# A change to a kernel

A Trainium2 kernel in raw Bass. Each change is traced through the code before it is run; then its result is given, and at the end why.

## The inputs

From the reference program:

~~~python
D_MODEL = 1024
BATCH = 1
SEQ = 2048
DEPTH = 1
DEC_BATCH = 8
DEC_SEQ = 8
PAST_LEN = 8192
PAGE_SIZE = 128
PLE_DIM = 256
NORM_EPS = 1e-6
GLA_HEADS = 4
GLA_DK = D_MODEL // 2 // GLA_HEADS
GLA_DV = D_MODEL // GLA_HEADS
GLA_KEY = GLA_HEADS * GLA_DK
GLA_VAL = GLA_HEADS * GLA_DV
GLA_LOWRANK = 16
GLA_TAU = 16.0
GLA_CHUNK = 64
DIL_GROUPS = ((128, 1), (512, 4), (2048, 16))
DIL_HEADS = 4
DIL_HD = 128
DIL_WIDTH = DIL_HEADS * DIL_HD
DIL_QKV = len(DIL_GROUPS) * DIL_WIDTH
IN_SPLITS = (GLA_KEY, GLA_KEY, GLA_VAL, GLA_VAL, GLA_LOWRANK,
             DIL_QKV, DIL_QKV, DIL_QKV, DIL_WIDTH, D_MODEL, D_MODEL)
IN_WIDTH = sum(IN_SPLITS)
kernel_name = "gla_dilated_window_gated_hybrid_step"
_drawn_inputs = setup_inputs
def setup_inputs(seed: int = 0) -> dict:
    key = jax.random.key(seed)
    ks = jax.random.split(key, 24)
    f32 = jnp.float32
    nrm = lambda k, shape, sc: jax.random.normal(k, shape, f32) * sc
    buf_len = [min(w, PAST_LEN) for (w, _) in DIL_GROUPS]
    return {
        "x_prompt": nrm(ks[0], (BATCH, SEQ, D_MODEL), 1.0),
        "x_sample": nrm(ks[1], (DEC_BATCH, DEC_SEQ, D_MODEL), 1.0),
        "state_gla": nrm(ks[2], (DEPTH, DEC_BATCH, GLA_HEADS, GLA_DK, GLA_DV), 1.0),
        "cache_kv_w128": nrm(ks[3], (DEPTH, DEC_BATCH, buf_len[0], 2, DIL_HEADS, DIL_HD), 1.0),
        "cache_kv_w512": nrm(ks[4], (DEPTH, DEC_BATCH, buf_len[1], 2, DIL_HEADS, DIL_HD), 1.0),
        "cache_kv_w2048": nrm(ks[5], (DEPTH, DEC_BATCH, buf_len[2], 2, DIL_HEADS, DIL_HD), 1.0),
        "p_prompt": nrm(ks[6], (DEPTH, BATCH, SEQ, PLE_DIM), 1.0),
        "p_sample": nrm(ks[7], (DEPTH, DEC_BATCH, DEC_SEQ, PLE_DIM), 1.0),
        "g_pre": 1.0 + nrm(ks[8], (DEPTH, D_MODEL), 0.02),
        "g_post": 1.0 + nrm(ks[9], (DEPTH, D_MODEL), 0.02),
        "w_in": nrm(ks[10], (DEPTH, D_MODEL, IN_WIDTH), D_MODEL ** -0.5),
        "w_gla_lr": nrm(ks[11], (DEPTH, GLA_LOWRANK, GLA_KEY), GLA_LOWRANK ** -0.5),
        "b_gla_lr": nrm(ks[12], (DEPTH, GLA_KEY), 0.02),
        "g_gla_norm": 1.0 + nrm(ks[13], (DEPTH, GLA_VAL), 0.02),
        "w_gla_branch": nrm(ks[14], (DEPTH, GLA_VAL, D_MODEL), GLA_VAL ** -0.5),
        "w_dil_branch": nrm(ks[15], (DEPTH, DIL_WIDTH, D_MODEL), DIL_WIDTH ** -0.5),
        "w_out": nrm(ks[16], (DEPTH, D_MODEL, D_MODEL), D_MODEL ** -0.5),
        "w_ple_proj": nrm(ks[17], (DEPTH, PLE_DIM, D_MODEL), PLE_DIM ** -0.5),
        "w_ple_gate": nrm(ks[18], (DEPTH, D_MODEL, D_MODEL), D_MODEL ** -0.5),
    }
def setup_inputs(seed=0):
    import zlib
    import numpy as np
    out = dict(_drawn_inputs(seed))
    spreads = {}
    factors = {'g_post': 4.255, 'b_gla_lr': 6.569, 'g_gla_norm': 4.157}
    for name, (base, spread) in spreads.items():
        noise = np.random.default_rng([zlib.crc32(name.encode()), seed]).standard_normal(out[name].shape)
        drawn = base * np.exp(spread * noise) if base else spread * noise
        out[name] = __import__('jax').numpy.asarray(drawn.astype(out[name].dtype))
    for name, factor in factors.items():
        out[name] = (out[name] * factor).astype(out[name].dtype)
    return out
~~~

## The kernel

This version passes the check below. Parts that the changes do not touch are left out, as marked.

~~~python
from contextlib import ExitStack
import numpy as np
import concourse.bass as bass
from concourse import mybir
F32 = mybir.dt.float32
F16 = mybir.dt.float16
ALU = mybir.AluOpType
ACT = mybir.ActivationFunctionType
AX_X = mybir.AxisListType.X
P = 128
BANK = 512
D_MODEL = 1024
SEQ = 2048
DEC_BATCH = 8
DEC_SEQ = 8
SAMPLES = DEC_BATCH * DEC_SEQ
TOKENS = SEQ + SAMPLES
# ... lines 18 to 20 left out
HEADS = 4
GLA_DK = 128
GLA_DV = 256
GLA_KEY = HEADS * GLA_DK
GLA_VAL = HEADS * GLA_DV
LOWRANK = 16
GLA_TAU = 16.0
GLA_CHUNK = 64
HD = 128
# ... lines 30 to 38 left out
U_GQ = 0
U_GK = GLA_KEY
U_GV = 2 * GLA_KEY
# ... lines 42 to 48 left out
U_WIDTH = U_GB + D_MODEL
COLUMN_TILES = U_WIDTH // BANK
PIECE = 2
PIECES = K_TILES // PIECE
W_SCALE = 64.0
START = 1
def apart(eng):
    eng.nop(nofuse=True)
class Core:
    def __init__(self, nc):
        self.nc = nc
# ... lines 60 to 63 left out
    def bind(self, ctx, prefix=""):
        nc = self.nc
        sems = []
        ctx.callback(self.clear, sems)
        def sb(name, shape, dt=F32):
            return ctx.enter_context(nc.sbuf_tensor(prefix + name, shape, dt))
        def sem(name, start=START):
            sems.append(nc.alloc_semaphore(name=prefix + name))
            if start:
                nc.gpsimd.sem_inc(sems[-1], start)
            return sems[-1]
        def banks(name):
            return [ctx.enter_context(nc.psum_tensor(f"{prefix}{name}{b}", [P, BANK], F32)) for b in range(8)]
        return sb, sem, banks
def normalize_inputs(core, x_prompt, x_sample, g_pre, w_view, raw, raw_loaded, identity, xn_hi, xn_lo):
    nc = core.nc
    with ExitStack() as ctx:
        sb, sem, banks = core.bind(ctx)
# ... lines 82 to 96 left out
        scaled = sem("scaled")
# ... lines 98 to 105 left out
        def wait(eng, sem, n):
            if n > 0:
                eng.wait_ge(sem, START + n)
# ... lines 109 to 138 left out
        def _(act):
# ... lines 140 to 149 left out
            for i, (tiles, rows) in enumerate(GROUPS_X):
# ... lines 151 to 153 left out
                for k in range(K_TILES):
                    act.wait_ge(turned_ready, START + i * K_TILES + k + 1)
                    act.activation(xn_hi[:, k, i * BANK:i * BANK + n], turned[k][:, :n], ACT.Copy,
                                   scale=g[:, k:k + 1]).then_inc(hi_ready, 1)
        @block.vector
        def _(dve):
            def scale(i):
                tiles, rows = GROUPS_X[i]
                dve.wait_ge(rstd_ready, START + i + 1)
                for t in range(tiles):
                    dve.tensor_scalar(x[i % 2][:rows, t, :], x[i % 2][:rows, t, :], rstd[i % 2][:rows, t:t + 1], None,
                                      ALU.mult).then_inc(scaled, 1)
            scale(0)
            dve.wait_ge(g_loaded, START + 16)
            for i, (tiles, rows) in enumerate(GROUPS_X):
# ... lines 169 to 171 left out
                for k in range(K_TILES):
                    dve.wait_ge(hi_ready, START + i * K_TILES + k + 1)
                    dve.scalar_tensor_tensor(out=xn_lo[:, k, i * BANK:i * BANK + n], in0=turned[k][:, :n],
                                             scalar=g[:, k:k + 1], in1=xn_hi[:, k, i * BANK:i * BANK + n],
                                             op0=ALU.mult, op1=ALU.subtract).then_inc(lo_ready, 1)
        @block.tensor
        def _(pe):
            pe.wait_ge(ident_ready, START + 1)
            for i, (tiles, rows) in enumerate(GROUPS_X):
                pe.wait_ge(scaled, START + i * TILES + tiles)
                for k in range(K_TILES):
                    wait(pe, lo_ready, (i - 1) * K_TILES + k + 1)
                    for t in range(tiles):
                        last = pe.transpose(turned[k][:, t * P:t * P + rows], x[i % 2][:rows, t, k * P:(k + 1) * P],
                                            identity[:rows, :rows])
                    last.then_inc(turned_ready, 1)
def window_mask():
    i, j = np.arange(SPAN)[:, None], np.arange(SPAN)[None, :]
    before = np.where(j >= i, 0.0, MASKED)
    own = np.where(j <= i, 0.0, MASKED)
    return np.concatenate([before, own], axis=1).astype(np.float32)
# ... lines 193 to 198 stand in the diff
    return np.broadcast_to(row.reshape(1, -1), (P, HEADS * halves * C)).copy()
CACHE_BLOCKS = [(g, r) for g, (_, dil) in enumerate(WINDOWS) for r in range(min(dil, DEC_SEQ))]
N_CACHE = len(CACHE_BLOCKS)
N_BLOCKS = N_CACHE + 1
NEW_KEYS = GROUPS * DEC_SEQ
KEYS = N_CACHE * P + NEW_KEYS
QUAD = 32
PER_BANK = BANK // P
SCORE_BANKS = -(-N_BLOCKS // PER_BANK)
def sample_mask():
    mask = np.full((P, KEYS), MASKED, np.float32)
    for t in range(DEC_SEQ):
        one = np.full(KEYS, MASKED, np.float32)
# ... lines 212 to 215 left out
        for g, (window, dil) in enumerate(WINDOWS):
            back = t - np.arange(DEC_SEQ)
            one[N_CACHE * P + g * DEC_SEQ:][:DEC_SEQ][(back >= 0) & (back % dil == 0)] = 0.0
        mask[t::QUAD] = one
    return mask
SLOTS = 2
TILE_SLOTS = TOKEN_TILES * SLOTS
ORDER = ([U_GQ, U_GK, U_GV, U_GV + BANK]
         + [column + g * WIDTH for g in range(GROUPS) for column in (U_DQ, U_DK, U_DV)]
# ... lines 225 to 233 stand in the diff
CUT_SLOT, CUT_PERIOD = 170, 10
def wait(eng, sem, n):
    if n > 0:
        eng.wait_ge(sem, n)
class Stores:
    def __init__(self, sem):
        self.stored = [[sem(f"stored{e}{s}", start=0) for s in range(2)] for e in range(2)]
    def wait_tiles(self, eng, tiles):
        for e in range(2):
            for s in range(2):
                n = sum(1 for m in range(tiles * TOKEN_TILES) if m % 2 == e and m // 2 % 2 == s)
                wait(eng, self.stored[e][s], n * 16)
class Gla:
    def __init__(self, core, bind, bank, U, row0, C, halves, steps, period, state_in, state_out, L, w_lr, b_lr, causal, starts,
                 identity, OA, name):
        sb, sem = bind
        self.U, self.row0, self.C, self.halves, self.steps, self.period = U, row0, C, halves, steps, period
        self.state_in, self.state_out, self.L, self.w_lr, self.b_lr = state_in, state_out, L, w_lr, b_lr
        self.causal, self.starts, self.identity, self.OA = causal, starts, identity, OA
# ... lines 253 to 255 left out
        self.qk = [sb(f"qk{s}", [T, 2 * GLA_KEY]) for s in range(2)]
        self.v = [sb(f"v{s}", [T, GLA_VAL]) for s in range(2)]
        self.z = sb("z", wide)
        self.log_a = sb("log_a", wide)
        self.decay = sb("decay", wide)
        self.grow = sb("grow", wide)
        self.to_end = sb("to_end", wide)
        self.shrink, self.end_decay = self.decay, self.to_end
        self.q_in = [sb(f"q_in{s}", wide) for s in range(2)]
        self.k_inv = sb("k_inv", wide)
        self.k_end = sb("k_end", wide)
        self.q_late = sb("q_late", [P, HEADS, C])
        self.k_early = sb("k_early", [P, HEADS, C])
        self.carry = [sb(f"carry{s}", [P, HEADS]) for s in range(2)]
        self.att = [sb(f"att{s}", [T, HEADS, T]) for s in range(2)]
        self.k_endT = [sb(f"k_endT{s}", [T, HEADS, P]) for s in range(2)]
        self.o = [sb(f"o{s}", [T, GLA_VAL]) for s in range(2)]
        self.state = [sb(f"state{s}", [P, HEADS, GLA_DV]) for s in range(2)]
        self.new_state = [self.state[1], self.state[0]] if self.carried else [sb(f"new_state{s}", [P, HEADS, GLA_DV]) for s in range(2)]
        self.lowrank = sb("lowrank", [LOWRANK + 1, steps * T])
        self.decay_w = sb("decay_w", [LOWRANK + 1, GLA_KEY])
        self.causal_sb = sb("causal_sb", [T, HEADS, T])
        self.starts_sb = sb("starts_sb", [P, HEADS * T])
        self.Z = self.KE = bank[0]
        self.Q = self.ATT = bank[1]
        self.K = bank[2]
        self.S = [bank[2], bank[1]]
        self.O = [bank[3], bank[4]]
        def one(x):
            return sem(f"{name}_{x}", start=0)
        def two(x):
            return [one(f"{x}{s}") for s in range(2)]
        self.const_loaded = one("const_loaded")
        self.decay_loaded = one("decay_loaded")
        self.zeroed = one("zeroed")
        self.qk_loaded, self.v_loaded, self.state_loaded = two("qk_loaded"), two("v_loaded"), two("state_loaded")
        self.o_stored, self.state_stored = two("o_stored"), two("state_stored")
        self.z_made = one("z_made")
        self.qk_turned = one("qk_turned")
        self.z_abs_ready = one("z_abs_ready")
        self.z_exp_ready = one("z_exp_ready")
        self.z_log_ready = one("z_log_ready")
        self.log_a_ready = one("log_a_ready")
        self.decay_ready = one("decay_ready")
        self.to_end_ready = one("to_end_ready")
        self.grow_ready = one("grow_ready")
        self.end_ready = one("end_ready")
        self.shrink_ready = one("shrink_ready")
        self.crossing_ready = one("crossing_ready")
        self.scaled = one("scaled")
        self.att_made = one("att_made")
        self.k_end_turned = one("k_end_turned")
        self.att_kept = one("att_kept")
        self.k_end_kept = one("k_end_kept")
        self.products = one("products")
        self.state_ready = one("state_ready")
        self.o_made = one("o_made")
        self.o_kept = one("o_kept")
    def parts(self, r):
        p = self.period
        def step(offset):
            c, at = divmod(r - offset, p)
            return c if at == 0 and 0 <= c < self.steps else None
        return step(0), step(1), step(p - 1), step(p)
    def rows(self, c):
        return slice(self.row0 + c * self.T, self.row0 + (c + 1) * self.T)
    def flat(self, tile):
        return tile[:, :, :, :].rearrange("p h b c -> p (h b c)") if len(tile.shape) == 4 else tile[:, :, :].rearrange("p h c -> p (h c)")
    def part(self, bank, half):
        return bank[:, :HEADS * self.T].rearrange("p (h b c) -> p h b c", h=HEADS, b=self.halves)[:, :, half, :]
    def done(self, eng):
        n = self.steps
        wait(eng, self.state_ready, n)
        for s in range(2):
            wait(eng, self.o_stored[s], n // 2 * 16)
        if self.carried:
            wait(eng, self.state_stored[0], 16)
        else:
            for s in range(2):
                wait(eng, self.state_stored[s], n // 2 * 16)
    def load(self, q, c):
        s = c % 2
        wait(q, self.qk_turned, c - 1)
        q.dma_start(self.qk[s][:, :], self.U[self.rows(c), U_GQ:U_GQ + 2 * GLA_KEY]).then_inc(self.qk_loaded[s], 16)
        wait(q, self.o_made, c - 1)
        q.dma_start(self.v[s][:, :], self.U[self.rows(c), U_GV:U_GV + GLA_VAL]).then_inc(self.v_loaded[s], 16)
        if not self.carried:
            wait(q, self.state_ready, c - 1)
            q.dma_start(self.state[s][:, :, :], self.state_in[c].rearrange("h d e -> d h e")).then_inc(self.state_loaded[s], 16)
# ... lines 345 to 351 left out
    def queue(self, q, r):
# ... lines 353 to 357 left out
        c, at = divmod(r - 2 + p, p)
        if at == 0 and 1 <= c < self.steps:
            self.load(q, c)
        c, at = divmod(r - p - 1, p)
# ... lines 362 to 427 left out
    def scalar(self, act, r):
        decays, prepare, attend, finish = self.parts(r)
        T, flat = self.T, self.flat
# ... lines 431 to 459 left out
    def start(self, dve):
        for s in range(2):
            dve.memset(self.att[s][:, :, :], 0.0).then_inc(self.zeroed, 1)
        if self.carried:
            dve.memset(self.state[0][:, :, :], 0.0).then_inc(self.zeroed, 1)
        dve.wait_ge(self.zeroed, 3 if self.carried else 2)
        dve.wait_ge(self.const_loaded, 32)
    def vector(self, dve, r):
        decays, prepare, attend, finish = self.parts(r)
        T, C, halves, flat, part, wide = self.T, self.C, self.halves, self.flat, self.part, self.wide
# ... lines 470 to 478 left out
        if finish is not None:
# ... lines 480 to 491 left out
            last.then_inc(self.state_ready, 1)
        if decays is not None:
            c = decays
            dve.wait_ge(self.z_log_ready, c + 1)
            dve.scalar_tensor_tensor(out=flat(self.log_a), in0=self.Z[:, :HEADS * T], scalar=0.0, in1=flat(self.z),
                                     op0=ALU.min, op1=ALU.subtract).then_inc(self.log_a_ready, 1)
        if prepare is not None:
            c, s = prepare, prepare % 2
            grow, end_decay, decay, to_end = self.grow, self.end_decay, self.decay, self.to_end
            dve.wait_ge(self.log_a_ready, c + 1)
            dve.tensor_tensor_scan(flat(decay), self.starts_sb[:, :], flat(self.log_a), 0.0,
                                   ALU.mult, ALU.add).then_inc(self.decay_ready, 1)
            dve.wait_ge(self.decay_ready, c + 1)
            dve.tensor_tensor(to_end[:, :, :, :], decay[:, :, :, C - 1:C].to_broadcast(wide), decay[:, :, :, :],
                              ALU.subtract).then_inc(self.to_end_ready, 1)
            dve.wait_ge(self.qk_turned, c + 1)
            dve.wait_ge(self.grow_ready, c + 1)
            wait(dve, self.o_made, c - 1)
            wait(dve, self.att_made, c)
            wait(dve, self.k_end_turned, c)
            scale = GLA_DK ** -0.5
            if halves == 2:
                dve.scalar_tensor_tensor(out=self.q_late[:, :, :], in0=part(self.Q, 1), scalar=scale, in1=grow[:, :, 1, :],
                                         op0=ALU.mult, op1=ALU.mult).then_inc(self.crossing_ready, 1)
            dve.scalar_tensor_tensor(out=self.q_in[s][:, :, 0, :], in0=part(self.Q, 0), scalar=scale, in1=grow[:, :, 0, :],
                                     op0=ALU.mult, op1=ALU.mult)
            dve.wait_ge(self.end_ready, c + 1)
            dve.tensor_tensor(self.k_end[:, :, halves - 1, :], part(self.K, halves - 1), end_decay[:, :, halves - 1, :], ALU.mult)
            ends = [grow[:, :, b, C - 1:C] for b in range(halves)]
            if halves == 2:
                dve.tensor_tensor(self.k_early[:, :, :], part(self.K, 0), end_decay[:, :, 0, :], ALU.mult).then_inc(self.crossing_ready, 1)
                dve.wait_ge(self.crossing_ready, c * 2 + 2)
                dve.tensor_tensor(self.q_in[s][:, :, 1, :], self.q_late[:, :, :], ends[0].to_broadcast([P, HEADS, C]), ALU.mult)
                dve.tensor_tensor(self.k_end[:, :, 0, :], self.k_early[:, :, :], ends[1].to_broadcast([P, HEADS, C]), ALU.mult)
                dve.tensor_tensor(self.carry[s][:, :].unsqueeze(2), ends[0], ends[1], ALU.mult)
            else:
# ... lines 528 to 533 stand in the diff
        sb, sem = bind
        self.U, self.mask_in, self.identity, self.OG = U, mask_in, identity, OG
        self.q = [sb(f"q{s}", [P, BLOCKS, HD]) for s in range(2)]
        self.k = [sb(f"k{s}", [P, BLOCKS, HD]) for s in range(2)]
        self.v = [sb(f"v{s}", [P, BLOCKS, HD]) for s in range(2)]
        self.qT = [sb(f"qT{s}", [P, P]) for s in range(2)]
# ... lines 540 to 547 left out
        def one(x):
            return sem(f"win_{x}", start=0)
        self.mask_loaded = one("mask_loaded")
        self.qk_loaded = [one(f"qk_loaded{s}") for s in range(2)]
        self.v_loaded = [one(f"v_loaded{s}") for s in range(2)]
# ... lines 553 to 577 left out
    def load(self, q, g, h):
        s, n = h % 2, g * HEADS + h
        wait(q, self.turned, (n - 1) * BLOCKS)
        for tile, column in ((self.q, U_DQ), (self.k, U_DK)):
            at = column + g * WIDTH + h * HD
            for src, dst in self.pieces(self.U[0:SEQ, at:at + HD], tile[s][:, :, :], g):
                q.dma_start(dst, src).then_inc(self.qk_loaded[s], 16)
# ... lines 585 to 587 left out
        at = U_DV + g * WIDTH + h * HD
        for src, dst in self.pieces(self.U[0:SEQ, at:at + HD], self.v[s][:, :, :], g):
            q.dma_start(dst, src).then_inc(self.v_loaded[s], 16)
    def queue(self, q, g, r):
# ... lines 592 to 596 left out
        h, at = divmod(r - 6 + BLOCKS, BLOCKS)
# ... lines 598 to 600 left out
        h, at = divmod(r - 5 - BLOCKS, BLOCKS)
# ... lines 602 to 607 left out
    def done(self, eng):
        wait(eng, self.summed, GROUPS * self.STEPS)
        for h in range(HEADS - 2, HEADS):
            wait(eng, self.stored[h % 2], self.moved(GROUPS - 1, h, 1))
# ... lines 612 to 647 left out
    def scalar(self, act, g, r):
        if 0 <= r < self.STEPS:
            n, h, b, _, dil = self.at(g, r)
            act.wait_ge(self.turned, n + 1)
            wait(act, self.scored, n - 1)
            act.activation(self.qT[n % 2][:, :], self.TURN[:, 0:P], ACT.Copy)
            act.activation(self.kT[:, b, :], self.TURN[:, P:2 * P], ACT.Copy).then_inc(self.turned_kept, 1)
        if 2 <= r < self.STEPS + 2:
            n, h, b, a, _ = self.at(g, r - 2)
            act.wait_ge(self.top_ready, n + 1)
            wait(act, self.prob_turned, n - 1)
            result = self.result[h % 2]
            act.activation(self.prob[n % 2][:, a:, :], self.score[n % 2][:, a:, :], ACT.Exp, scale=SCALE,
                           bias=result[:, b, HD:HD + 1], accum_out=result[:, b, HD + 1:HD + 2]).then_inc(self.weighed, 1)
# ... lines 662 to 686 left out
class Samples:
    K_PIECES = [(0, 0, 1), (1, 0, 4), (2, 0, 4), (2, 4, 8)]
    def __init__(self, bind, bank, U, caches, mask_in, identity, OG):
        sb, sem = bind
        self.U, self.caches, self.mask_in, self.identity, self.OG = U, caches, mask_in, identity, OG
# ... lines 692 to 707 left out
        def one(x):
            return sem(f"sw_{x}", start=0)
        self.mask_loaded = one("mask_loaded")
        self.zeroed = one("zeroed")
        self.q_loaded = one("q_loaded")
        self.k_loaded = [one(f"k_loaded{p}") for p in range(len(self.K_PIECES) + 1)]
        self.v_loaded = one("v_loaded")
# ... lines 715 to 726 left out
        self.o_kept = one("o_kept")
        self.o_stored = [one(f"o_stored{s}") for s in range(2)]
# ... lines 729 to 744 left out
        rows = slice(SEQ + c * DEC_SEQ, SEQ + (c + 1) * DEC_SEQ)
        q.dma_start(self.q[:, :], self.U[rows, U_DQ:U_DQ + GROUPS * WIDTH]).then_inc(self.q_loaded, 16)
    def load_new(self, q, c, tile, column, sem):
        rows = slice(SEQ + c * DEC_SEQ, SEQ + (c + 1) * DEC_SEQ)
# ... lines 749 to 764 left out
    def queue(self, q, r):
        last = len(self.K_PIECES)
# ... lines 767 to 787 left out
    def done(self, eng):
        for s in range(2):
            wait(eng, self.o_stored[s], DEC_BATCH // 2 * HEADS * 16)
# ... lines 791 to 854 left out
    def scalar(self, act, r):
        c, u = divmod(r, SAMPLE_PERIOD)
        if not 0 <= c < DEC_BATCH:
            return
        for n in self.turned(u):
            act.wait_ge(self.k_turned, c * N_BLOCKS + n + 1)
            wait(act, self.block_scored, c * N_BLOCKS + n - 1)
            keys = P if n < N_CACHE else NEW_KEYS
            act.activation(self.kT[n % 2][:, :, :keys], self.KT[n % 2][:, :].rearrange("p (h k) -> p h k", h=HEADS)[:, :, :keys],
                           ACT.Copy).then_inc(self.k_kept, 1)
        if u == 8:
            act.wait_ge(self.top_ready, c + 1)
            result = self.result[c % 2]
            act.activation(self.prob[:, :], self.prob[:, :], ACT.Exp, scale=SCALE, bias=result[:, HD:HD + 1],
                           accum_out=result[:, HD + 1:HD + 2]).then_inc(self.weighed, 1)
    def start(self, dve):
        dve.memset(self.qT[:, :, :], 0.0).then_inc(self.zeroed, 1)
        dve.wait_ge(self.zeroed, 1)
        dve.wait_ge(self.mask_loaded, 16)
# ... lines 874 to 909 left out
class Cutter:
    def __init__(self, bind, weights, g_gla, cut_hi, cut_lo):
        sb, sem = bind
        self.g_gla, self.cut_hi, self.cut_lo = g_gla, cut_hi, cut_lo
        self.slices = [(name, w[0].rearrange("(k p) n -> p k n", p=P), k) for name, w in weights for k in range(w.shape[1] // P)]
        self.raw = sb("cut_raw", [P, D_MODEL])
        self.hi = sb("cut_hi", [P, D_MODEL], F16)
        self.lo = sb("cut_lo", [P, D_MODEL], F16)
        self.gains = sb("cut_gains", [P, GLA_VAL // P])
        def one(x):
            return sem(f"cut_{x}", start=0)
        self.gains_loaded = one("gains_loaded")
        self.gains_ready = one("gains_ready")
        self.loaded = one("loaded")
        self.hi_cut = one("hi_cut")
        self.lo_cut = one("lo_cut")
        self.stored = one("stored")
# ... lines 927 to 932 left out
    def queue(self, sp, r):
        i = self.at(r + 5)
        if i is not None:
            wait(sp, self.lo_cut, i)
            _, view, k = self.slices[i]
            sp.dma_start(self.raw[:, :], view[:, k, :]).then_inc(self.loaded, 16)
        i = self.at(r - 1)
        if i is not None:
            sp.wait_ge(self.lo_cut, i + 1)
            sp.dma_start(self.cut_hi[:, i, :], self.hi[:, :]).then_inc(self.stored, 16)
            sp.dma_start(self.cut_lo[:, i, :], self.lo[:, :]).then_inc(self.stored, 16)
    def done(self, eng):
        wait(eng, self.stored, 32 * len(self.slices))
    def scalar(self, act, r):
        i = self.at(r)
        if i is not None:
            if i == 0:
                act.wait_ge(self.gains_ready, 1)
            act.wait_ge(self.loaded, 16 * (i + 1))
            wait(act, self.stored, 32 * i)
            act.activation(self.hi[:, :], self.raw[:, :], ACT.Copy, scale=self.gain(i)).then_inc(self.hi_cut, 1)
    def vector(self, dve, r):
        i = self.at(r)
        if i is not None:
            dve.wait_ge(self.hi_cut, i + 1)
            dve.scalar_tensor_tensor(out=self.lo[:, :], in0=self.raw[:, :], scalar=self.gain(i), in1=self.hi[:, :],
                                     op0=ALU.mult, op1=ALU.subtract).then_inc(self.lo_cut, 1)
    def start(self, pool):
        with pool.bass.allow_non_contiguous_dma(reason="gains, once"):
            pool.dma_start(self.gains[:, :], self.g_gla[0].rearrange("(k p) -> p k", p=P)).then_inc(self.gains_loaded, 16)
        pool.wait_ge(self.gains_loaded, 16)
        pool.tensor_scalar(self.gains[:, :], self.gains[:, :], W_SCALE, None, ALU.mult).then_inc(self.gains_ready, 1)
def project_and_attend(core, a, w_view, raw, raw_loaded, xn_hi, xn_lo, U, L, OG, OA, cut_hi, cut_lo, weights, identity, outs):
    nc = core.nc
    state_prompt, state_sample = outs[2:4]
    kv_prompt, kv_sample = outs[4:7], outs[7:10]
    caches = [a["cache_kv_w128"], a["cache_kv_w512"], a["cache_kv_w2048"]]
    with ExitStack() as ctx:
        sb, sem, banks = core.bind(ctx)
# ... lines 972 to 974 left out
        bank = banks("out")
        out, side = bank[0:3], bank[3:8]
        with ExitStack() as region:
            samples = Samples((core.bind(region)[0], sem), side, U, caches, a["sample_mask"], identity, OG)
        with ExitStack() as region:
            cutter = Cutter((core.bind(region)[0], sem), weights, a["g_gla_norm"], cut_hi, cut_lo)
            with ExitStack() as part:
                early = core.bind(part)[0]
                glr = early("glr", [P, K_TILES, LOWRANK])
                glr_hi = early("glr_hi", [P, K_TILES, LOWRANK], F16)
                glr_lo = early("glr_lo", [P, K_TILES, LOWRANK], F16)
                lowrank = early("lowrank", [LOWRANK + 1, TOKENS])
                empty = early("empty", [SAMPLES, (GROUPS - 1) * HEADS, HD + 2])
            with ExitStack() as part:
# ... lines 989 to 997 stand in the diff
        stored = stores.stored
        glr_loaded = sem("glr_loaded", start=0)
        lowrank_stored = sem("lowrank_stored", start=0)
        ones_ready = sem("ones_ready", start=0)
        empty_ready = sem("empty_ready", start=0)
        empty_stored = sem("empty_stored", start=0)
# ... lines 1004 to 1072 left out
        def _(pool):
# ... lines 1074 to 1091 left out
            for q in range(ALL_SLOTS):
# ... lines 1093 to 1098 left out
                done = (n - 1 - GLA_TILES) // 3
# ... lines 1100 to 1113 left out
        def cut_lo_piece(dve, i):
            n, p = divmod(i, PIECES)
            part = slice(p * PIECE, (p + 1) * PIECE)
# ... lines 1117 to 1147 left out
        def _(dve):
            dve.wait_ge(glr_loaded, 16)
            dve.wait_ge(glr_cut, 1)
            dve.scalar_tensor_tensor(out=glr_lo[:, :, :], in0=glr[:, :, :], scalar=W_SCALE, in1=glr_hi[:, :, :],
                                     op0=ALU.mult, op1=ALU.subtract).then_inc(glr_cut, 1)
# ... lines 1153 to 1155 left out
            for c in range(LOWRANK_CHUNKS):
                n = min(BANK, TOKENS - c * BANK)
                dve.wait_ge(glr_made, c + 1)
                dve.tensor_scalar(lowrank[0:LOWRANK, c * BANK:c * BANK + n], bank[c][0:LOWRANK, :n], 1.0 / W_SCALE, None,
                                  ALU.mult).then_inc(glr_kept, 1)
            for q in range(ALL_SLOTS):
                m, half = divmod(q, SLOTS)
                n, t = divmod(m, TOKEN_TILES)
                if n < COLUMN_TILES:
# ... lines 1165 to 1167 left out
                    if half == 1 and m % 2 == 1:
                        move_out(dve, m, lambda o, x: dve.tensor_scalar(o, x, 1.0 / W_SCALE, None, ALU.mult))
                cutter.vector(dve, q - CUT_SLOT)
                if q == GLA_SLOT - 1:
                    dve.wait_ge(lowrank_stored, 16)
                    dve.wait_ge(empty_stored, 16)
                    prompt_gla.start(dve)
# ... lines 1175 to 1183 stand in the diff
                    samples.start(dve)
                samples.vector(dve, q - SAMPLE_SLOT)
        @block.tensor
        def _(pe):
            pe.wait_ge(glr_cut, 2)
            for c in range(LOWRANK_CHUNKS):
# ... lines 1190 to 1217 left out
def mix_outputs(core, U, OG, OA, x_prompt, x_sample, p_prompt, p_sample, cut_hi, cut_lo, first, slices, g_post, identity, y_prompt, y_sample):
    nc = core.nc
    with ExitStack() as ctx:
        sb, sem, banks = core.bind(ctx, "mix_")
# ... lines 1222 to 1247 left out
        bank = banks("mix")
# ... lines 1249 to 1305 left out
        def _(sp):
# ... lines 1307 to 1321 left out
            def step(j, slots, early_rows, late_rows):
                for s in slots:
                    if s in early_rows:
                        sp.wait_ge(turned, START + chunk(j, "z", s, Z_CHUNKS - 1) + 1)
                        early(j + 2, s, early_rows[s])
                    sp.wait_ge(y_ready[s], START + j + 1)
                    if isinstance(j, int) and j == PAIRS:
                        sp.dma_start(y_sample.rearrange("b t d -> (b t) d"), x[s][:SAMPLES, :]).then_inc(y_stored[s], 16)
                    else:
                        sp.dma_start(y_prompt[0, tile_rows(2 * j + s), :], x[s][:, :]).then_inc(y_stored[s], 16)
                    if s in late_rows:
                        sp.wait_ge(y_stored[s], START + (j + 1) * 16)
                        late(j + 1, s, late_rows[s])
# ... lines 1335 to 1349 left out
        def _(pool):
# ... lines 1351 to 1362 left out
            def step(j, slots, rows, next_slots, next_rows):
                def link(instruction, s, step):
                    instruction.then_inc(m_step[s], 1)
                    pool.wait_ge(m_step[s], START + j * 3 + step)
                for s in next_slots:
                    norm_a(j + 1, s, next_rows)
                for s in slots:
                    pool.wait_ge(mean_m_ready[s], START + (j + 1) * 2)
                    link(pool.tensor_tensor(mean_m[s][:rows, 0:1], mean_m[s][:rows, 0:1], mean_m[s][:rows, 1:2], ALU.add), s, 1)
                    apart(pool)
                    link(pool.tensor_scalar(mean_m[s][:rows, 0:1], mean_m[s][:rows, 0:1], NORM_EPS, None, ALU.add), s, 2)
                    pool.wait_ge(h_ready[s], START + j)
                    link(pool.tensor_tensor(rstd_m[s][:rows, :], mean_m[s][:rows, 0:1], power[:rows, 0:1], ALU.pow), s, 3)
                    apart(pool)
                    pool.tensor_scalar(rstd_m[s][:rows, :], rstd_m[s][:rows, :], 1.0 / W_SCALE, None, ALU.mult).then_inc(rstd_m_ready[s], 1)
            iterations(pool, before, step)
        @block.scalar
        def _(act):
            for name in first:
                part = slice(first[name], first[name] + slices[name])
# ... lines 1383 to 1411 left out
            def step(j, slots, rows, next_slots, next_rows):
# ... lines 1413 to 1429 left out
                def gate(s):
                    act.wait_ge(gate_made[s], START + j + 1)
                    act.wait_ge(h_ready[s], START + j + 1)
                    for n in range(2):
                        act.activation(gb[s][:rows, n * BANK:(n + 1) * BANK], GATE[s][n][:rows, :], ACT.Sigmoid,
                                       scale=1.0 / W_SCALE).then_inc(gate_ready[s], 1)
# ... lines 1436 to 1455 left out
        def _(dve):
# ... lines 1457 to 1464 left out
            def prepare(q, s, rows):
                done = [0]
# ... lines 1467 to 1486 left out
                flat = share[s][:rows, :, :].rearrange("p g h -> p (g h)")
# ... lines 1488 to 1509 left out
            def step(j, slots, rows, next_slots, next_rows):
                def merge(s):
                    dve.wait_ge(y_made[s], START + j + 1)
                    dve.wait_ge(gates_ready[s], START + (j + 1) * 2)
                    for n in range(2):
                        part = slice(n * BANK, (n + 1) * BANK)
# ... lines 1516 to 1525 left out
                def add_out(s):
                    dve.wait_ge(rstd_m_ready[s], START + j + 1)
                    for n in range(2):
                        part = slice(n * BANK, (n + 1) * BANK)
# ... lines 1530 to 1534 left out
                def add_ple(s):
                    dve.wait_ge(proj_made[s], START + j + 1)
                    dve.wait_ge(gate_ready[s], START + (j + 1) * 2)
                    for n in range(2):
                        part = slice(n * BANK, (n + 1) * BANK)
# ... lines 1540 to 1568 left out
        def _(pe):
            def turn(j, stage, s, n, blocks, rows):
# ... lines 1571 to 1599 left out
            def step(j, slots, rows, next_slots, next_rows):
# ... lines 1601 to 1648 left out
def build(nc, a, outs):
# ... lines 1650 to 1654 left out
    U = nc.dram_tensor("U", (TOKENS, U_WIDTH), F32).ap()
    OG = nc.dram_tensor("OG", (TOKENS, GROUPS, HEADS * (HD + 2)), F32).ap()
    OA = nc.dram_tensor("OA", (TOKENS, GLA_VAL), F32).ap()
    L = nc.dram_tensor("L", (LOWRANK + 1, TOKENS), F32).ap()
    cut_hi = nc.dram_tensor("CUT_HI", (P, sum(slices.values()), D_MODEL), F16).ap()
    cut_lo = nc.dram_tensor("CUT_LO", (P, sum(slices.values()), D_MODEL), F16).ap()
    core = Core(nc)
    with ExitStack() as whole:
        sb, _, _ = core.bind(whole)
        identity = sb("identity", [P, P])
        with ExitStack() as until_projected:
            sb, sem, _ = core.bind(until_projected)
            xn_hi = sb("xn_hi", [P, K_TILES, TOKENS], F16)
            xn_lo = sb("xn_lo", [P, K_TILES, TOKENS], F16)
            raw = [sb(f"raw{s}", [P, PIECE, BANK]) for s in range(2)]
            raw_loaded = [sem(f"raw_loaded{s}", start=0) for s in range(2)]
            w_view = a["w_in"][0].rearrange("(k p) n -> p k n", p=P)
            normalize_inputs(core, a["x_prompt"], a["x_sample"], a["g_pre"], w_view, raw, raw_loaded, identity, xn_hi, xn_lo)
            project_and_attend(core, a, w_view, raw, raw_loaded, xn_hi, xn_lo, U, L, OG, OA, cut_hi, cut_lo, weights, identity, outs)
        mix_outputs(core, U, OG, OA, a["x_prompt"], a["x_sample"], a["p_prompt"], a["p_sample"], cut_hi, cut_lo, first, slices,
# ... lines 1675 to 1682 stand in the diff
_OUTS = [(1, SEQ, D_MODEL), (DEC_BATCH, DEC_SEQ, D_MODEL), (1, 1, HEADS, GLA_DK, GLA_DV),
         (1, DEC_BATCH, HEADS, GLA_DK, GLA_DV)] \
    + [(1, 1, w, 2, HEADS, HD) for w, _ in WINDOWS] + [(1, DEC_BATCH, w, 2, HEADS, HD) for w, _ in WINDOWS]
def kernel(**inputs):
    import concourse.bacc as _bacc
    from concourse.bass_utils import run_bass_kernel_spmd as _run
# ... lines 1689 to 1694 left out
    outs = [nc.dram_tensor(f"out_{i}", shape, F32, kind="ExternalOutput").ap() for i, shape in enumerate(_OUTS)]
# ... lines 1696 to 1698 left out
~~~

## The check

Each version is built for the chip and then run in the instruction-level simulator with its race detector on. The run must end, and the outputs must be finite and agree with the reference within bounds. A version can fail by a data race, a semaphore race, a deadlock, NaN or inf, wrong values, a read of memory that it has not written, or a refusal by the build. The simulator fills memory that was never written with NaN and refuses most reads of bytes that still belong to an earlier tile. The race detector takes semaphore waits and drains, with what follows from them, as order. Queue order serves between TensorE's matmuls and transposes, except in the row-tile case below; on another engine it does not order a compute instruction's write after an earlier compute instruction's read, whatever the distance. It also counts as data races, when nothing orders them, two engines on one PSUM bank and 32-partition quadrant, reads included; two matmuls from different row tiles of one tiling mode into one bank and quadrant; and two Pool instructions in which different Q7 cores both read or both write the same 16 partitions, the cores being counted from each operand's start partition. A wait on an engine's compute instruction covers its earlier compute instructions. Most reads of SBUF or PSUM bytes last written under another tensor's name are refused, padding included.

## Change 1, to the kernel above

~~~diff
--- before.py
+++ after.py
@@ -193,6 +193,11 @@
 def causal_mask(T):
     one = (np.arange(T)[:, None] <= np.arange(T)[None, :]).astype(np.float32)
     return np.tile(one, (1, HEADS))
+def causal_quarters():
+    one = np.zeros((P, P), np.float32)
+    for at in range(0, P, QUAD):
+        one[at:at + DEC_SEQ, at:at + DEC_SEQ] = np.arange(DEC_SEQ)[:, None] <= np.arange(DEC_SEQ)[None, :]
+    return np.tile(one, (1, HEADS))
 def scan_starts(C, halves):
     row = np.ones((HEADS * halves, C), np.float32)
     row[:, 0] = 0.0
@@ -225,9 +230,9 @@
          + [U_GG, U_GG + BANK, U_DG, U_GA, U_GA + BANK, U_GB, U_GB + BANK])
 GLA_TILES = 4
 GLA_SLOT, GLA_PERIOD = GLA_TILES * TILE_SLOTS + 4, 6
-GLA_SAMPLE_SLOT, GLA_SAMPLE_PERIOD = 246, 4
-WINDOW_SLOTS = [290, 364, 450]
-SAMPLE_SLOT, SAMPLE_PERIOD = 528, 15
+GLA_SAMPLE_SLOT = 246
+WINDOW_SLOTS = [274, 348, 450]
+SAMPLE_SLOT, SAMPLE_PERIOD = 526, 15
 SHIFT_PIECES = ((128, 1), (512, 2), (2048, 8))
 SHIFTS = DEC_BATCH * sum(n for _, n in SHIFT_PIECES) * 16
 ALL_SLOTS = max(COLUMN_TILES * TILE_SLOTS, SAMPLE_SLOT + DEC_BATCH * SAMPLE_PERIOD + 2)
@@ -528,6 +533,220 @@
                 dve.tensor_copy(self.carry[s][:, :].unsqueeze(2), ends[0])
             dve.wait_ge(self.shrink_ready, c + 1)
             dve.tensor_tensor(flat(self.k_inv), self.K[:, :HEADS * T], flat(self.shrink), ALU.mult).then_inc(self.scaled, 1)
+class SampleGla:
+    SETS = DEC_BATCH // 4
+    STEPS = SETS * HEADS
+    FIRST = 5
+    LAST = FIRST + 2 * STEPS
+    def __init__(self, bind, bank, U, state_in, state_out, L, w_lr, b_lr, causal, starts, identity, OA):
+        sb, sem = bind
+        self.U, self.state_in, self.state_out, self.L, self.w_lr, self.b_lr = U, state_in, state_out, L, w_lr, b_lr
+        self.causal, self.starts, self.identity, self.OA = causal, starts, identity, OA
+        tokens = [P, HEADS, DEC_BATCH, DEC_SEQ]
+        self.turn = sb("turn", [P, self.STEPS, P])
+        self.qk = self.turn[:SAMPLES, :, :].rearrange("p n c -> p (n c)")
+        self.v = sb("v", [P, self.SETS, GLA_VAL])
+        self.z = sb("z", tokens)
+        self.log_a = sb("log_a", tokens)
+        self.decay = sb("decay", tokens)
+        self.grow = sb("grow", tokens)
+        self.to_end = sb("to_end", tokens)
+        self.q_in = sb("q_in", [P, HEADS, self.SETS * P])
+        self.k_inv = sb("k_inv", [P, HEADS, self.SETS * P])
+        self.k_end = sb("k_end", [P, HEADS, self.SETS * P])
+        self.carry = sb("carry", [P, HEADS, DEC_BATCH])
+        self.att = sb("att", [P, self.SETS, HEADS * P])
+        self.o = sb("o", [P, GLA_VAL])
+        self.state = sb("state", [P, DEC_BATCH, HEADS, GLA_DV])
+        self.lowrank = sb("lowrank", [LOWRANK + 1, SAMPLES])
+        self.decay_w = sb("decay_w", [LOWRANK + 1, GLA_KEY])
+        self.causal_sb = sb("causal_sb", [P, HEADS * P])
+        self.starts_sb = sb("starts_sb", [P, HEADS * SAMPLES])
+        self.Z, self.QK = bank[0], bank[1]
+        self.ATT, self.KE = bank[0:2], bank[2:4]
+        self.S = [[bank[q][:, s * GLA_DV:(s + 1) * GLA_DV] for q in range(4)] for s in range(2)]
+        self.O = [bank[4][:, s * GLA_DV:(s + 1) * GLA_DV] for s in range(2)]
+        def one(x):
+            return sem(f"sample_{x}", start=0)
+        self.const_loaded = one("const_loaded")
+        self.decay_loaded = one("decay_loaded")
+        self.zeroed = one("zeroed")
+        self.qk_loaded, self.v_loaded = one("qk_loaded"), one("v_loaded")
+        self.state_loaded = [one(f"state_loaded{s}") for s in range(self.SETS)]
+        self.o_stored, self.state_stored = one("o_stored"), one("state_stored")
+        self.z_made = one("z_made")
+        self.qk_turned = one("qk_turned")
+        self.z_abs_ready = one("z_abs_ready")
+        self.z_exp_ready = one("z_exp_ready")
+        self.z_log_ready = one("z_log_ready")
+        self.log_a_ready = one("log_a_ready")
+        self.decay_ready = one("decay_ready")
+        self.to_end_ready = one("to_end_ready")
+        self.grow_ready = one("grow_ready")
+        self.end_ready = one("end_ready")
+        self.shrink_ready = one("shrink_ready")
+        self.scaled = one("scaled")
+        self.att_made = one("att_made")
+        self.k_end_turned = one("k_end_turned")
+        self.att_kept = one("att_kept")
+        self.k_end_kept = one("k_end_kept")
+        self.products = one("products")
+        self.state_ready = one("state_ready")
+        self.o_made = one("o_made")
+        self.o_kept = one("o_kept")
+    def step(self, r):
+        i, at = divmod(r - self.FIRST, 2)
+        return i if at == 0 and 0 <= i < self.STEPS else None
+    def flat(self, tile):
+        return tile[:, :, :, :].rearrange("p h b t -> p (h b t)")
+    def places(self, tile):
+        return tile[:, :, :].rearrange("p h (b x) -> p h b x", x=QUAD)[:, :, :, :DEC_SEQ]
+    def rows(self, b):
+        return slice(SEQ + b * DEC_SEQ, SEQ + (b + 1) * DEC_SEQ)
+    def done(self, eng):
+        wait(eng, self.state_ready, self.STEPS)
+        wait(eng, self.o_stored, DEC_BATCH * 16)
+        wait(eng, self.state_stored, DEC_BATCH * 16)
+    def load(self, pool):
+        pool.dma_start(self.qk, self.U[SEQ:TOKENS, U_GQ:U_GQ + 2 * GLA_KEY]).then_inc(self.qk_loaded, 16)
+        pool.dma_start(self.lowrank[:, :], self.L[:, SEQ:TOKENS]).then_inc(self.decay_loaded, 16)
+        pool.dma_start(self.decay_w[0:LOWRANK, :], self.w_lr[0]).then_inc(self.decay_loaded, 16)
+        pool.dma_start(self.decay_w[LOWRANK:LOWRANK + 1, :], self.b_lr).then_inc(self.decay_loaded, 16)
+        pool.dma_start(self.starts_sb[:, :], self.starts).then_inc(self.const_loaded, 16)
+        pool.dma_start(self.causal_sb[:, :], self.causal).then_inc(self.const_loaded, 16)
+        for tile in (self.q_in, self.k_inv, self.k_end, self.v, self.att):
+            pool.memset(tile[:, :, :], 0.0).then_inc(self.zeroed, 1)
+        pool.wait_ge(self.zeroed, 5)
+        for b in range(DEC_BATCH):
+            at = b % 4 * QUAD
+            pool.dma_start(self.v[at:at + DEC_SEQ, b // 4, :], self.U[self.rows(b), U_GV:U_GV + GLA_VAL]).then_inc(self.v_loaded, 16)
+        for b in range(DEC_BATCH):
+            pool.dma_start(self.state[:, b, :, :], self.state_in[b].rearrange("h d e -> d h e")).then_inc(self.state_loaded[b // 4], 16)
+    def queue(self, pool, r):
+        if r == -6:
+            self.load(pool)
+        i = self.step(r - 1)
+        if i is not None and i % HEADS == HEADS - 1:
+            s = i // HEADS
+            pool.wait_ge(self.o_kept, i + 1)
+            for b in range(4 * s, 4 * s + 4):
+                at = b % 4 * QUAD
+                pool.dma_start(self.OA[self.rows(b), :], self.o[at:at + DEC_SEQ, :]).then_inc(self.o_stored, 16)
+            pool.wait_ge(self.state_ready, i + 1)
+            for b in range(4 * s, 4 * s + 4):
+                pool.dma_start(self.state_out[b].rearrange("h d e -> d h e"), self.state[:, b, :, :]).then_inc(self.state_stored, 16)
+    def tensor(self, pe, r):
+        if r == 0:
+            pe.wait_ge(self.decay_loaded, 48)
+            for h in range(HEADS):
+                last = pe.matmul(self.Z[:, h * SAMPLES:(h + 1) * SAMPLES], self.decay_w[:, h * P:(h + 1) * P], self.lowrank[:, :],
+                                 start=True, stop=True)
+            last.then_inc(self.z_made, 1)
+            pe.wait_ge(self.qk_loaded, 16)
+            for n in range(2 * HEADS):
+                last = pe.transpose(self.QK[:, n * SAMPLES:(n + 1) * SAMPLES], self.qk[:, n * P:(n + 1) * P], self.identity[:SAMPLES, :SAMPLES])
+            last.then_inc(self.qk_turned, 1)
+        if r == 3:
+            pe.wait_ge(self.scaled, 1)
+            for n in range(self.STEPS):
+                s, h = divmod(n, HEADS)
+                last = pe.transpose(self.KE[s][:, h * P:(h + 1) * P], self.k_end[:, h, s * P:(s + 1) * P], self.identity[:, :])
+            last.then_inc(self.k_end_turned, 1)
+            for n in range(self.STEPS):
+                s, h = divmod(n, HEADS)
+                last = pe.matmul(self.ATT[s][:, h * P:(h + 1) * P], self.k_inv[:, h, s * P:(s + 1) * P], self.q_in[:, h, s * P:(s + 1) * P],
+                                 start=True, stop=True)
+            last.then_inc(self.att_made, 1)
+        i = self.step(r)
+        if i is not None:
+            s, h = divmod(i, HEADS)
+            if i == 0:
+                pe.wait_ge(self.v_loaded, DEC_BATCH * 16)
+                pe.wait_ge(self.k_end_kept, self.SETS)
+                pe.wait_ge(self.att_kept, self.SETS)
+            if h == 0:
+                pe.wait_ge(self.state_loaded[s], 4 * 16)
+            wait(pe, self.o_kept, i - 1)
+            out, dv = self.O[i % 2], slice(h * GLA_DV, (h + 1) * GLA_DV)
+            pe.matmul(out, self.att[:, s, h * P:(h + 1) * P], self.v[:, s, dv], start=True, stop=False)
+            for q in range(4):
+                b, at = 4 * s + q, q * QUAD
+                last = pe.matmul(out[at:at + DEC_SEQ, :], self.q_in[:, h, b * QUAD:b * QUAD + DEC_SEQ], self.state[:, b, h, :],
+                                 start=False, stop=True)
+            last.then_inc(self.o_made, 1)
+            wait(pe, self.state_ready, i - 1)
+            for q in range(4):
+                at = q * QUAD
+                last = pe.matmul(self.S[i % 2][q], self.turn[at:at + DEC_SEQ, i, :],
+                                 self.v[at:at + DEC_SEQ, s, dv], start=True, stop=True)
+            last.then_inc(self.products, 1)
+    def scalar(self, act, r):
+        flat = self.flat
+        if r == 0:
+            act.wait_ge(self.z_made, 1)
+            act.activation(flat(self.z), self.Z[:, :HEADS * SAMPLES], ACT.Abs).then_inc(self.z_abs_ready, 1)
+            act.wait_ge(self.z_abs_ready, 1)
+            act.activation(flat(self.z), flat(self.z), ACT.Exp, scale=-1.0).then_inc(self.z_exp_ready, 1)
+            act.wait_ge(self.z_exp_ready, 1)
+            act.activation(flat(self.z), flat(self.z), ACT.Ln, bias=1.0).then_inc(self.z_log_ready, 1)
+        if r == 1:
+            act.wait_ge(self.decay_ready, 1)
+            act.activation(flat(self.grow), flat(self.decay), ACT.Exp, scale=1.0 / GLA_TAU).then_inc(self.grow_ready, 1)
+            act.wait_ge(self.to_end_ready, 1)
+            act.activation(flat(self.to_end), flat(self.to_end), ACT.Exp, scale=1.0 / GLA_TAU).then_inc(self.end_ready, 1)
+            act.wait_ge(self.grow_ready, 1)
+            act.activation(flat(self.decay), flat(self.decay), ACT.Exp, scale=-1.0 / GLA_TAU).then_inc(self.shrink_ready, 1)
+        if r == 3:
+            act.wait_ge(self.k_end_turned, 1)
+            act.wait_ge(self.qk_turned, 1)
+            for s in range(self.SETS):
+                act.activation(self.turn[:, s * HEADS:(s + 1) * HEADS, :].rearrange("p n c -> p (n c)"), self.KE[s][:, :],
+                               ACT.Copy).then_inc(self.k_end_kept, 1)
+        i = self.step(r)
+        if i is not None:
+            s, h = divmod(i, HEADS)
+            act.wait_ge(self.o_made, i + 1)
+            if h == 0:
+                wait(act, self.o_stored, s * 4 * 16)
+            act.activation(self.o[:, h * GLA_DV:(h + 1) * GLA_DV], self.O[i % 2], ACT.Copy).then_inc(self.o_kept, 1)
+    def vector(self, dve, r):
+        flat = self.flat
+        if r == 0:
+            dve.wait_ge(self.const_loaded, 32)
+            dve.wait_ge(self.z_log_ready, 1)
+            dve.scalar_tensor_tensor(out=flat(self.log_a), in0=self.Z[:, :HEADS * SAMPLES], scalar=0.0, in1=flat(self.z),
+                                     op0=ALU.min, op1=ALU.subtract).then_inc(self.log_a_ready, 1)
+            dve.wait_ge(self.log_a_ready, 1)
+            dve.tensor_tensor_scan(flat(self.decay), self.starts_sb[:, :], flat(self.log_a), 0.0, ALU.mult, ALU.add).then_inc(self.decay_ready, 1)
+            dve.wait_ge(self.decay_ready, 1)
+            dve.tensor_tensor(self.to_end[:, :, :, :], self.decay[:, :, :, DEC_SEQ - 1:DEC_SEQ].to_broadcast([P, HEADS, DEC_BATCH, DEC_SEQ]),
+                              self.decay[:, :, :, :], ALU.subtract).then_inc(self.to_end_ready, 1)
+        if r == 1:
+            q, k = (self.QK[:, n * HEADS * SAMPLES:(n + 1) * HEADS * SAMPLES].rearrange("p (h b t) -> p h b t", h=HEADS, t=DEC_SEQ) for n in range(2))
+            dve.wait_ge(self.zeroed, 5)
+            dve.wait_ge(self.qk_turned, 1)
+            dve.wait_ge(self.grow_ready, 1)
+            dve.scalar_tensor_tensor(out=self.places(self.q_in), in0=q, scalar=GLA_DK ** -0.5, in1=self.grow[:, :, :, :],
+                                     op0=ALU.mult, op1=ALU.mult)
+            dve.tensor_copy(self.carry[:, :, :].unsqueeze(3), self.grow[:, :, :, DEC_SEQ - 1:DEC_SEQ])
+            dve.wait_ge(self.end_ready, 1)
+            dve.tensor_tensor(self.places(self.k_end), k, self.to_end[:, :, :, :], ALU.mult)
+            dve.wait_ge(self.shrink_ready, 1)
+            dve.tensor_tensor(self.places(self.k_inv), k, self.decay[:, :, :, :], ALU.mult).then_inc(self.scaled, 1)
+        if r == 3:
+            dve.wait_ge(self.att_made, 1)
+            for s in range(self.SETS):
+                dve.copy_predicated(self.att[:, s, :], self.causal_sb[:, :].bitcast(mybir.dt.int32), self.ATT[s][:, :]).then_inc(self.att_kept, 1)
+        i = self.step(r)
+        if i is not None:
+            s, h = divmod(i, HEADS)
+            dve.wait_ge(self.o_made, i + 1)
+            dve.wait_ge(self.products, i + 1)
+            for q in range(4):
+                b = 4 * s + q
+                last = dve.scalar_tensor_tensor(out=self.state[:, b, h, :], in0=self.state[:, b, h, :], scalar=self.carry[:, h, b:b + 1],
+                                                in1=self.S[i % 2][q], op0=ALU.mult, op1=ALU.add)
+            last.then_inc(self.state_ready, 1)
 class Windows:
     STEPS = HEADS * BLOCKS
     def __init__(self, bind, bank, U, mask_in, identity, OG):
@@ -989,9 +1208,8 @@
                 prompt_gla = Gla(core, (core.bind(part, "prompt_")[0], sem), side, U, 0, GLA_CHUNK, 2, SEQ // (2 * GLA_CHUNK), GLA_PERIOD, None,
                                  state_prompt[0], L, a["w_gla_lr"], a["b_gla_lr"], a["causal_prompt"], a["starts_prompt"], identity, OA, "prompt")
             with ExitStack() as part:
-                sample_gla = Gla(core, (core.bind(part, "sample_")[0], sem), side, U, SEQ, DEC_SEQ, 1, DEC_BATCH, GLA_SAMPLE_PERIOD,
-                                 a["state_gla"][0], state_sample[0], L, a["w_gla_lr"], a["b_gla_lr"], a["causal_sample"],
-                                 a["starts_sample"], identity, OA, "sample")
+                sample_gla = SampleGla((core.bind(part, "sample_")[0], sem), side, U, a["state_gla"][0], state_sample[0], L,
+                                       a["w_gla_lr"], a["b_gla_lr"], a["causal_sample"], a["starts_sample"], identity, OA)
             with ExitStack() as part:
                 windows = Windows((core.bind(part)[0], sem), side, U, a["window_mask"], identity, OG)
         stores = Stores(sem)
@@ -1175,9 +1393,6 @@
                 prompt_gla.vector(dve, q - GLA_SLOT)
                 for g in range(GROUPS):
                     windows.vector(dve, g, q - WINDOW_SLOTS[g])
-                if q == GLA_SAMPLE_SLOT - 1:
-                    prompt_gla.done(dve)
-                    sample_gla.start(dve)
                 sample_gla.vector(dve, q - GLA_SAMPLE_SLOT)
                 if q == SAMPLE_SLOT - 2:
                     windows.done(dve)
@@ -1675,8 +1890,8 @@
                     a["g_post"], identity, y_prompt, y_sample)
 def constants():
     return {"window_mask": window_mask(), "sample_mask": sample_mask(),
-            "causal_prompt": causal_mask(2 * GLA_CHUNK), "causal_sample": causal_mask(DEC_SEQ),
-            "starts_prompt": scan_starts(GLA_CHUNK, 2), "starts_sample": scan_starts(DEC_SEQ, 1)}
+            "causal_prompt": causal_mask(2 * GLA_CHUNK), "causal_sample": causal_quarters(),
+            "starts_prompt": scan_starts(GLA_CHUNK, 2), "starts_sample": scan_starts(DEC_SEQ, DEC_BATCH)}
 _INS = ["x_prompt", "x_sample", "state_gla", "cache_kv_w128", "cache_kv_w512", "cache_kv_w2048", "p_prompt", "p_sample",
         "g_pre", "g_post", "w_in", "w_gla_lr", "b_gla_lr", "g_gla_norm", "w_gla_branch", "w_dil_branch", "w_out",
         "w_ple_proj", "w_ple_gate"]
~~~

### Trace

1. The diff, hunk by hunk.
- `causal_quarters`: a [128, 512] mask with 8×8 triangles at partitions 0, 32, 64, 96.
- Slots: `WINDOW_SLOTS` 290→274, 364→348; `SAMPLE_SLOT` 528→526; the sample period is dropped.
- `SampleGla`: new SBUF tiles with `qk` a view of `turn`. On `side`: Z=bank 0, QK=bank 1, ATT=banks 0,1, KE=banks 2,3, S=halves of banks 0 to 3, O=halves of bank 4. New `sample_*` semaphores.
- The constructor call is swapped.
- The vector block loses `prompt_gla.done(dve)` and `sample_gla.start(dve)`.
- Constants: `causal_sample` [128, 512]; `starts_sample` is 4·8·8 = 256 wide, equal to `HEADS * SAMPLES`.

2. Space. Bytes per partition: turn 4096, v 8192, five token tiles 5120, q_in/k_inv/k_end 12288, carry 128, att 4096, o 4096, state 32768, lowrank 256, decay_w 2048, causal 2048, starts 1024: 76160. The prompt `Gla`, which reuses the same region, holds about 69000 by its printed tiles. `xn_hi` and `xn_lo` add 67584. Some of the other tiles are left out, so no total can be formed.

3. Removed waits. `prompt_gla.done(dve)` kept vector writes off bytes of the prompt pass. Vector work at r = 0 now waits on `const_loaded` 32 and `z_log_ready`, and TensorE waits on `decay_loaded` 48; all follow from `load(pool)` at r = −6, slot 240. Whether Pool waits for the prompt pass before `load` is in lines left out. The removed memsets are replaced by five Pool memsets counted on `zeroed`, met by `wait_ge(self.zeroed, 5)` on both Pool and vector. Each memset covers 128 partitions from partition 0 of a separate tile, so every core stays on its own 16 partitions.

4. First writes. `places` writes only 8 of each 32 columns of q_in, k_inv and k_end, and v gets rows `at:at + 8`; the remainder is memset zero. `turn` rows 0 to 63 are loaded as qk; all 128 rows are written by the copy at r = 3 before the S matmuls read them. `o` is written whole per head before its store. No unwritten read appears.

5. Banks at r = 3. Does ATT[0] overwrite Z, or ATT[1] overwrite QK, under a reader? `pe.wait_ge(self.scaled, 1)` follows the last vector read of QK, and covers the earlier `log_a` instruction, which itself waited on `z_log_ready` after the scalar Abs read of Z. The scalar copy into `turn` waits on `qk_turned`, so the transposes have read qk. Scalar reads banks 2,3 while TensorE writes banks 0,1. In-place `Exp` on `decay` waits on `grow_ready` and comes after `to_end_ready`, which covers the vector read of decay.

6. Bank 4, trip by trip. `self.O = [bank[4][:, s * GLA_DV:(s + 1) * GLA_DV] ...]`: with GLA_DV = 256 fp32, O[0] is columns 0 to 255 and O[1] columns 256 to 511 of one 2 KiB bank.
- i = 0 (r = 5): TensorE writes O[0] on 128 partitions, `o_made` becomes 1. Scalar waits `o_made` ≥ 1, copies O[0], `o_kept` becomes 1.
- i = 1 (r = 7): `wait(pe, self.o_kept, i - 1)` is n = 0, and `wait` emits nothing for n ≤ 0. `pe.matmul(out, self.att[...], ..., start=True, stop=False)` writes O[1], bank 4, all four quadrants.
- i = 4: waits `o_kept` ≥ 3, which covers copies 0 to 2; copy 3 may still be reading O[1] while O[0] is written. The `state_loaded[1]` wait concerns DMA only.
- i = 7: waits `o_kept` ≥ 6; copy 6 is uncovered.

7. Does another wait order the matmul of trip 1 after the copy of trip 0? Between them TensorE has `wait(pe, self.state_ready, i - 1)` of trip 0, n = −1, nothing. Projection matmuls of slots 252 to 253 interleave, and their waits are left out. They use the three banks of `out`; a chain through scalar's `move_out` would have to cover every pair of trips, and on odd `m` the evacuation is on vector. The printed lines give no order. The Trainium skill, "PSUM — Partial Sum Buffer", states that two engines on one bank and quadrant collide even at disjoint columns. The scalar read of O[i % 2] and the TensorE write of the other half form such a pair.

8. Banks 0 to 3. `self.S[s][q]` is half s of bank q. Trip 0 writes S[0][q] after `k_end_kept` 2 and `att_kept` 2, so KE and ATT are drained. Vector reads S[0][q] after `products` ≥ 1. Trip 1 has `wait(pe, self.state_ready, 0)`, nothing, and writes S[1][q] into the same banks on 128 partitions. Trip 7 waits for 6, leaving the vector reads of trip 6 open. This is a second two-engine bank conflict, with vector as the reader, on every trip after the first.

9. Row tiles. The four S matmuls contract over partitions 0, 32, 64, 96 and each goes to its own bank q, so these four do not meet. The O matmuls all start at operand partition 0, and their outputs `out[at:at + 8]` start at multiples of 32.

10. Accumulation in O. The first matmul has `start=True` over 128 partitions and sets the bits of its 256 columns; the four with `start=False` add. Clearing bits of the other half leaves its data, and that group is already complete. q_in column `b * QUAD` equals s·128 + q·32, matching `places`. The values are consistent.

11. Operand legality. `scalar_tensor_tensor(out=self.places(self.q_in), in0=q, ...)` carries partition plus three free dims, where the passing code used two. The Trainium skill does not say whether this instruction accepts that, so a build refusal stays possible. Each vector instruction takes at most one PSUM tensor input; `copy_predicated` has an int32 view as mask and both SBUF operands start at partition 0.

12. Remaining counts. `o_stored` reaches 64 after set 0, and scalar at i = 4 waits for 64; set 1's stores come only after `o_kept` ≥ 8, so no other increments can meet that wait. `state_loaded[s]` totals 64, `v_loaded` 128, both waited in full. State update waits on `o_made`, after TensorE's read of state. `LAST` = 21, slot 267, precedes windows at 274; the hand-over lines are left out.

13. Weighing. A refusal of the four-dim operand would come first but rests on builder behaviour that is not given. The conflicts in steps 6 to 8 follow from printed lines: both double buffers share banks while the waits `i - 1` allow one trip of overlap. The first is met at trip 1, bank 4, TensorE write against scalar read, followed by banks 0 to 3 against vector. The forecast is a data race by PSUM bank conflict.

Verdict before the run: it fails with a data race (chance of passing: 10 in 100).

### Result

The version failed with a data race.

~~~text
PsumBankConflict: PSUM bank conflict (core 0): PE WRITE(out7) and the earlier Activation READ(out7) both use PSUM bank 7, partitions 0-31, and nothing orders them: the earlier instruction is Activation instruction #317 and engine PE is only synchronized with Activation instructions through #315.
Prior Instruction I-2960 : ACT Activation wait:S[sample_o_made]>=1 out=[dt.float32@sample_o_set:[[1024, 128], [1, 256]]] in=[dt.float32@out7_set:[[512, 128], [1, 256]], 0, 1, 0] func=ActivationFunctionType.Copy  update:S[sample_o_kept]++1
Current Instruction I-13093 :  PE Matmult out=[dt.float32@out7_set+256:[[512, 128], [1, 256]]] in=[dt.float32@sample_v_set+256:[[2048, 128], [1, 256]], dt.float32@sample_att_set+128:[[1024, 128], [1, 128]]] start_tensor_calc=True stop_tensor_calc=False tile_size=(128, 128) tile_position=(0, 0) 
~~~

## Trying a fix

Step 6 found this: PE I-13093 is trip 1's first matmul into `out7` columns 256 onward, ACT I-2960 is trip 0's copy of columns 0 to 255, and `side[4]` is `out7`. Step 8's vector conflict is the same slip. Both waits must count `i`.

~~~diff
--- before.py
+++ after.py
@@ -667,5 +667,5 @@
             if h == 0:
                 pe.wait_ge(self.state_loaded[s], 4 * 16)
-            wait(pe, self.o_kept, i - 1)
+            wait(pe, self.o_kept, i)
             out, dv = self.O[i % 2], slice(h * GLA_DV, (h + 1) * GLA_DV)
             pe.matmul(out, self.att[:, s, h * P:(h + 1) * P], self.v[:, s, dv], start=True, stop=False)
@@ -675,5 +675,5 @@
                                  start=False, stop=True)
             last.then_inc(self.o_made, 1)
-            wait(pe, self.state_ready, i - 1)
+            wait(pe, self.state_ready, i)
             for q in range(4):
                 at = q * QUAD
~~~

Every O write now follows all earlier copies out of bank 4, and every S write follows all earlier vector reads of banks 0 to 3. Both counts are supplied by trip `i - 1`, two slots earlier, so no cycle of waits appears; space is unchanged. The remaining risk is a hidden fault at the hand-over: windows at 274 may load before the last sample stores at slot 266, in lines left out. Passing is likelier than not. Chance of passing: 76 in 100.

The patched version passed the check.

The pass confirms that the two waits together remove the reported pair and raise no other fault. No run had only one of them, so the `state_ready` line is not proven alone, and the patched version was not run on a chip. The patch cures the fault with no more order than the shared banks need. It gives up the overlap that the halves were for, so they are now useless. The risk named at the hand-over was a guess at left-out lines.

## Why change 1 failed

The rule is in the Trainium skill, "PSUM — Partial Sum Buffer": two engines may not use one bank and quadrant together, even at disjoint columns. In the replaced `Gla`, `self.O = [bank[3], bank[4]]` and `self.S = [bank[2], bank[1]]` put the heads `h // 2` = 0 and 1 in different banks; they do not alternate by trip, and `wait(pe, self.o_kept, c)` and `wait(pe, self.state_ready, c)` count every earlier trip. On a chip the run would be harmed whenever the two overlap, with error status 1004 and mostly wrong data for the reader (not run).

The trace in hindsight. Steps 6 and 7 decided it; the first conflict is the one that they forecast. One figure is false: step 2 gives the prompt `Gla` about 69000 bytes per partition, but its printed tiles sum to 75808, nearly the 76160 of `SampleGla`; the forecast did not rest on it. Step 7's doubt about an order through left-out projection waits is settled: TensorE was synchronized with ScalarE only through #315. Step 11's doubt is settled for this operand, as the build accepted it; that does not show that any operand with three free dims is accepted. Steps 2, 3 and 12 rested on left-out lines; the patched version keeps that space use, the removed `prompt_gla.done(dve)` and the slots, so what they left open raised no fault in this check. Step 8's second conflict was not reported, as the run stopped at the first; the patched version tightens that wait as well.

To carry over. When a change double-buffers PSUM results by column halves, work out which bank each half lies in: halves of one bank allow no overlap between TensorE and a ScalarE or VectorE reader on the same quadrants. With trips counted from 0, the write of trip i must then be ordered after i reads, not i − 1.
